# A change to a kernel

A Trainium2 kernel in Tile. Each change is traced through the code before it is run; then its result is given, and at the end why.

## The inputs

From the reference program:

~~~python
D_MODEL = 1024
BATCH = 1
SEQ = 1024
DEPTH = 2
DEC_BATCH = 1
DEC_SEQ = 2048
PAST_LEN = 128
N_EVEN = (DEPTH + 1) // 2
N_ODD = DEPTH // 2
EPS = 1e-6
F32 = jnp.float32
S5_WIDTH = D_MODEL // 2
S5_GROUP = 16
S5_GROUPS = S5_WIDTH // S5_GROUP
S5_STATE = 64
DT_MIN = 1e-3
DT_MAX = 1e-1
RW_WIDTH = D_MODEL // 2
RW_HEAD = 64
RW_HEADS = RW_WIDTH // RW_HEAD
RW_LORA_W = 64
RW_LORA_A = 64
RW_LN_EPS = 64e-5
RW_SHIFTED = 3 * RW_WIDTH + RW_LORA_W + RW_LORA_A
EVEN_IN = 2 * S5_WIDTH + RW_SHIFTED + RW_WIDTH
EVEN_MIX = S5_WIDTH + RW_WIDTH
AT_HEADS = 16
AT_KV_HEADS = 4
AT_GROUP = AT_HEADS // AT_KV_HEADS
AT_HEAD_DIM = D_MODEL // AT_HEADS
AT_WINDOW = 128
AT_BLOCK = 128
AT_WIDTH = AT_HEADS * AT_HEAD_DIM
AT_KV_WIDTH = AT_KV_HEADS * AT_HEAD_DIM
ODD_IN = 2 * AT_WIDTH + 2 * AT_KV_WIDTH
NEG_INF = -1e30
kernel_name = "hybrid_s5_rwkv7_swa_encoder"
~~~

The reference program's inputs, by name, type and shape:

~~~text
x_prompt: float32 [1, 1024, 1024]
x_sample: float32 [1, 2048, 1024]
ev_norm: float32 [1, 1024]
ev_w_in: float32 [1, 1024, 3200]
s5_a_re: float32 [1, 2, 32, 64]
s5_a_im: float32 [1, 2, 32, 64]
s5_log_dt: float32 [1, 2, 32]
s5_b_re: float32 [1, 2, 32, 64, 16]
s5_b_im: float32 [1, 2, 32, 64, 16]
s5_c_re: float32 [1, 2, 32, 16, 64]
s5_c_im: float32 [1, 2, 32, 16, 64]
s5_d: float32 [1, 512]
s5_glu_w: float32 [1, 512, 512]
s5_glu_b: float32 [1, 512]
rw_mu: float32 [1, 1664]
rw_w0: float32 [1, 2, 512]
rw_w_up: float32 [1, 2, 64, 512]
rw_a0: float32 [1, 512]
rw_a_up: float32 [1, 64, 512]
rw_k_k: float32 [1, 512]
rw_k_a: float32 [1, 512]
rw_r_k: float32 [1, 8, 64]
rw_ln_g: float32 [1, 512]
rw_ln_b: float32 [1, 512]
ev_w_out: float32 [1, 1024, 1024]
od_norm: float32 [1, 1024]
od_w_in: float32 [1, 1024, 2560]
at_q_norm: float32 [1, 64]
at_k_norm: float32 [1, 64]
at_sink: float32 [1, 16]
od_w_out: float32 [1, 1024, 1024]
~~~

## The kernel

This version passes the check below. Parts that the changes do not touch are left out, as marked.

~~~python
import itertools
import math
from bisect import insort
from collections import deque
from contextlib import ExitStack, contextmanager
import concourse.bass as bass
import concourse.tile as tile
from concourse import mybir
from concourse.masks import make_identity
F32 = mybir.dt.float32
F32R = mybir.dt.float32r
I32 = mybir.dt.int32
AF = mybir.ActivationFunctionType
ALU = mybir.AluOpType
PSUM = bass.MemoryType.PSUM
DRAM = bass.MemoryType.DRAM
MULT, ADD, SUB, MAX, MIN = ALU.mult, ALU.add, ALU.subtract, ALU.max, ALU.min
P = 128
# ... lines 19 to 30 left out
        self.need, self.at = need, t
# ... lines 32 to 36 left out
        self.at = max(self.at, t)
# ... lines 38 to 60 left out
class Plan:
# ... lines 62 to 80 left out
    def run(self):
        while self.tasks:
            best = {}
            for task in sorted(self.tasks, key=lambda x: x[0]):
# ... lines 85 to 91 left out
                if eng == "PE":
                    cost, cols = cost
# ... lines 94 to 122 left out
class Arena:
# ... lines 124 to 143 left out
    def find(free, size, grain):
# ... lines 145 to 160 left out
        (*_, r, a), lo, b = best
# ... lines 162 to 169 left out
    def tile(self, shape, dtype, name):
        if name not in self.made:
            self.made[name] = self.pool.tile(shape, dtype, name=name)
        return self.made[name]
class Asked:
    def __init__(self, root):
        self.root, self.list = root, []
    def take(self, size):
        self.list.append(size)
        return 0, 0, size
class Buffers:
    def __init__(self, arenas, bufs):
        self.arenas, self.bufs, self.rings = arenas, bufs, {}
    def tile(self, shape, dtype, name, bufs=None):
        ring = self.rings.setdefault(name, [0])
        n = bufs or self.bufs
        at = ring[0] % n
        ring[0] += 1
        size = math.prod(shape[1:])
        arena = self.arenas.get(dtype, self.arenas[F32])
        if size <= 64 and dtype != F32R:
            arena = self.arenas.get("small", arena)
        if len(ring) <= at + 1:
            ring.append((arena, *arena.take(size)))
        _, r, lo, hi = ring[at + 1]
        assert lo + size <= hi, name
        t = arena.root[r][:shape[0], lo:lo + size]
        if t.dtype != dtype:
            t = t.bitcast(dtype)
        if len(shape) == 2:
            return t
        dims = [f"d{i}" for i in range(1, len(shape))]
        return t.rearrange(f"p ({' '.join(dims)}) -> p {' '.join(dims)}", **dict(zip(dims, shape[1:])))
class Program:
# ... lines 204 to 207 left out
    def __init__(self, kern, st, groups):
        self.tc = tc = kern.tc
        nc = tc.nc
        self.ops, self.group, self.rank, self.seen, self.sums, self.pools = [], 0, 0, {}, {}, []
        self.tensor, self.scalar, self.vector = Engine(self, "PE", nc.tensor), Engine(self, "ACT", nc.scalar), Engine(self, "DVE", nc.vector)
# ... lines 213 to 216 left out
        with tc.tile_pool(name="dry", bufs=1) as pool, tc.tile_pool(name="dryp", bufs=1, space=PSUM) as psum:
            roots = [pool.tile([P, 16384], F32, name="dry")], [psum.tile([P, 512], F32, name="dry")]
            for _, *phases in groups:
# ... lines 220 to 222 left out
                asked.append([x.list for x in (*self.sbuf.values(), self.psum[F32])])
# ... lines 224 to 227 left out
        self.sbuf = {x: Arena([pool.tile([P, n or 1], F32R if x == F32R else F32, name=f"sb{i}")], 1, n) for i, (x, n) in enumerate(zip(self.sbuf, need))}
        pool = st.enter_context(tc.tile_pool(name="ps", bufs=1, space=PSUM))
# ... lines 230 to 235 left out
    def run(self, phases):
        self.pools = []
        with ExitStack() as st:
            for self.rank, phase in enumerate(phases):
                phase(st)
    @contextmanager
    def tile_pool(self, name, bufs=1, space=None):
        pool = Buffers(self.psum if space == PSUM else self.sbuf, bufs)
        self.pools.append(pool)
        yield pool
    def record(self, phases, slack):
# ... lines 247 to 251 left out
        at = [0.0] * len(n)
        for i in range(first, len(self.ops)):
            o = self.ops[i]
            r = o[3]
            at[r] += (0.99 / n[r]) if len(n) > 1 else 0.0
            self.ops[i] = o[:3] + (self.group + at[r], o[4], slack)
        for pool in self.pools:
            for ring in pool.rings.values():
                for arena, r, lo, hi in ring[1:]:
                    used = self.seen.get(arena.root[r].tensor.name, [])
                    arena.give(r, lo, hi, max((self.ops[i][3] + i * 1e-7 for q, _, i in used if q[2] < hi and lo < q[3]), default=-1.0))
# ... lines 263 to 276 left out
    @staticmethod
    def cost(eng, op, out, ins, a, k):
        n = max(math.prod(x.shape[1:]) for x in [out] + ins)
        if eng == "PE":
            if op == "transpose":
                return 0.055 if ins[0].dtype == F32R else 0.107
            m, n = (math.prod(x.shape[1:]) for x in ins[:2])
            return n / 2400 if ins[0].dtype == F32R else max(n / 600, m / 600 if n > 32 else m / 1200)
        column = sum(x.shape != out.shape and math.prod(x.shape[1:]) == 1 for x in ins)
# ... lines 286 to 291 stand in the diff
            if ALU.pow in a or ALU.pow in k.values():
                return 0.29 + 0.165 * n
            return 0.035 + n / 1200 if op in ("memset", "iota", "affine_select") else 0.147 + n * 0.0021
        return math.prod(out.shape) * 4 / 360e3
    def note(self, eng, op, fn, a, k):
        if self.dry:
            return
        isap = lambda x: hasattr(x, "tensor") and hasattr(x, "ap")
        outs = [k[n] for n in ("out", "accum_out") if isap(k.get(n))]
        rest = list(a)
        if "out" not in k:
            outs.insert(0, rest.pop(0))
        ins = [x for x in rest if isap(x)] + [x for n, x in k.items() if n not in ("out", "accum_out") and isap(x)]
        me = len(self.ops)
        deps = set()
        for x, write in [(x, False) for x in ins] + [(x, True) for x in outs]:
# ... lines 308 to 312 left out
            for o in old:
                q, w, at = o
                if (w or write) and at != me and q[0] < r[1] and r[0] < q[1] and q[2] < r[3] and r[2] < q[3]:
                    deps.add(at)
                    if write and r[0] <= q[0] and q[1] <= r[1] and r[2] <= q[2] and q[3] <= r[3]:
                        continue
                keep.append(o)
            keep.append((r, write, me))
# ... lines 321 to 326 left out
        self.ops.append((eng, self.cost(eng, op, outs[-1] if outs[-1] is not k.get("accum_out") else outs[0], ins, a, k), deps, self.rank, lambda: fn(*a, **k)))
    def put(self):
        ops = self.ops
        after = [[] for _ in ops]
        left = [0] * len(ops)
        early = [0.0] * len(ops)
        for i, (_, _, deps, *_) in enumerate(ops):
            left[i] = len(deps)
            for d in deps:
                after[d].append(i)
        clock = dict.fromkeys(("PE", "ACT", "DVE", "POOL", "SP"), 0.0)
        ready = {e: [] for e in clock}
        for i, o in enumerate(ops):
# ... lines 340 to 380 left out
class Kern:
# ... lines 382 to 395 left out
    NTW, ZL, RL = 1, 0.3, 3
    NTT, NRK = 1, 2
# ... lines 398 to 401 left out
    def __init__(self, tc, ins, outs, seg=512):
        self.tc, self.nc, self.ins, self.seg = tc, tc.nc, ins, seg
        self.seqs = [(ins["x_prompt"][0], outs[0][0]), (ins["x_sample"][0], outs[1][0])]
        self.L = [x.shape[0] for x, _ in self.seqs]
    def consts(self, cp):
        nc = self.nc
        self.ident = cp.tile([P, P], F32, name="ident")
        make_identity(nc, self.ident)
# ... lines 410 to 423 left out
    def dense_pools(self, st, hbufs, wbufs):
        tc = self.tc
        self.xp = st.enter_context(tc.tile_pool(name="xp", bufs=4))
        self.sm = st.enter_context(tc.tile_pool(name="sm", bufs=6))
        self.hp = st.enter_context(tc.tile_pool(name="hp", bufs=hbufs))
        self.wp = st.enter_context(tc.tile_pool(name="wp", bufs=wbufs))
        self.pst = st.enter_context(tc.tile_pool(name="pst", bufs=2, space=PSUM))
        self.psm = st.enter_context(tc.tile_pool(name="psm", bufs=4, space=PSUM))
    def norm_rows(self, xt, out):
# ... lines 433 to 436 left out
        rs = self.sm.tile([P, 1], F32, name="rs")
        nc.gpsimd.tensor_tensor(rs, ss, self.mhalf[:, 0:1], ALU.pow)
        nc.vector.tensor_scalar(out, xt, rs[:, 0:1], None, MULT)
    def normed_T(self, x_dram, t0, T, gain, keep=None):
        nc = self.nc
        groups = []
        for g0 in range(0, T, 512):
# ... lines 444 to 454 left out
            for k in range(KT):
                pt = self.pst.tile([P, 512], F32, name="pt")
# ... lines 457 to 473 left out
    def weight(self, w_cols, scale=1.0):
# ... lines 475 to 478 left out
        at = 0
# ... lines 480 to 484 left out
        nc.scalar.activation(hi, raw, AF.Copy, scale=scale)
# ... lines 486 to 496 left out
        ps = self.psm.tile([P, 512], F32, name="acc")
# ... lines 498 to 502 left out
    def spill_tiles(self, dp):
        self.sp = []
        for s, L in enumerate(self.L):
# ... lines 506 to 512 left out
            t["ys"] = [dp.tile([8, 16, 8, L // 8], F32, name=f"ys{s}_{p}") for p in range(4)]
# ... lines 514 to 538 left out
    def input_u(self, st):
        nc, tc = self.nc, self.tc
        W = self.ins["ev_w_in"][0]
        cp = st.enter_context(tc.tile_pool(name="iuc", bufs=1))
# ... lines 543 to 546 left out
        for s, L in enumerate(self.L):
            t = self.sp[s]
            for t0 in range(0, L, 1024):
                T = min(1024, L - t0)
                us = [op.tile([P, 8, min(1024, max(self.L)) // 8], F32, name=f"u{p}")[:, :, :T // 8] for p in range(4)]
# ... lines 552 to 576 left out
    def input_rkv(self, st):
        nc, ins, tc = self.nc, self.ins, self.tc
        W = ins["ev_w_in"][0]
        cp = st.enter_context(tc.tile_pool(name="p1c", bufs=1))
        col = lambda n, v: self.column(cp, v, n)
# ... lines 582 to 598 left out
        self.sm = st.enter_context(tc.tile_pool(name="sm", bufs=4))
        self.hp = st.enter_context(tc.tile_pool(name="hp", bufs=1))
        self.wp = st.enter_context(tc.tile_pool(name="wp", bufs=2))
# ... lines 602 to 605 left out
        psx = st.enter_context(tc.tile_pool(name="psx", bufs=2, space=PSUM))
        SEGW = min(max(self.L), self.seg) + (P if max(self.L) > self.seg else 0)
        for s, L in enumerate(self.L):
            t = self.sp[s]
            for t0 in range(0, L, self.seg):
                T = min(self.seg, L - t0)
# ... lines 612 to 619 left out
                def shifted(cb, bi, out):
# ... lines 621 to 634 left out
                    lr = op.tile([P, SEGW], F32, name="lr")
# ... lines 636 to 644 left out
                for p in range(4):
# ... lines 646 to 649 left out
                        pa = psx.tile([P, 512], F32, name="px")
# ... lines 651 to 655 left out
                    pss = psx.tile([P, 512], F32, name="px")
# ... lines 657 to 662 left out
                    rb = op.tile([P, SEGW], F32, name="lr")[:, :w]
                    nc.vector.tensor_copy(rb.rearrange("t (m c) -> t m c", c=64), ri.unsqueeze(2).broadcast_to([P, 2 * nt, 64]))
                    for c, n in chunks:
                        pr = psx.tile([P, 512], F32, name="px")
# ... lines 667 to 684 left out
                        pv = psx.tile([P, 512], F32, name="px")
# ... lines 686 to 688 left out
                        pn = psx.tile([P, 512], F32, name="px")
# ... lines 690 to 694 left out
    def gates(self, plan, st):
        nc, tc = self.nc, self.tc
        wp = st.enter_context(tc.tile_pool(name="gw", bufs=1))
        hp = st.enter_context(tc.tile_pool(name="gh", bufs=self.GH))
        zp = st.enter_context(tc.tile_pool(name="gz", bufs=2))
        pp = st.enter_context(tc.tile_pool(name="gp", bufs=2, space=PSUM))
        tiles = [(name, s, i) for name in ("zr", "zs") for s, L in enumerate(self.L) for i in range(L // P)]
        half = len(tiles) // 2
# ... lines 703 to 708 left out
        def weight(name, b, *waits):
            t = yield "SP", (1, 1.46), *waits
            W = self.ins["ev_w_zr"] if name == "zr" else self.ins["ev_w_in"][0][:, ZS0:ZS0 + 512]
            nc.sync.dma_start(w[:, :, P * b:P * b + P], W[:, P * b:P * b + P].rearrange("(k p) c -> p k c", p=P))
            ready[name, b].mark(t)
        def activation(n):
            name, s, i = tiles[n]
            t = yield "SP", (1, 1.46), hr
            h = hp.tile([P, KT, P], F32, name="h")
            nc.sync.dma_start(h, self.sp[s]["h"][i // 4][i % 4])
            acts[n] = h, hr.take()
            loaded[n].mark(t)
# ... lines 721 to 728 left out
        def store(name, s, i, ps, t, free):
            for m2 in (0, 2):
                t1 = yield "ACT", 0.27, t, zr
# ... lines 732 to 735 left out
                t1 = yield "DVE", 0.34, t1
# ... lines 737 to 739 left out
                t1 = yield "SP", (1, 0.37), t1 + self.ZL
# ... lines 741 to 799 left out
        def unit(n, s, t0, m2, ps, t, free):
            for e in range(2):
                m = m2 + e
                t1 = yield "ACT", 0.36, t, zr
# ... lines 804 to 808 left out
                t1 = yield "DVE", 0.34, t1
# ... lines 810 to 813 left out
                t1 = yield "SP", (1, 0.37), t1 + self.ZL
# ... lines 815 to 836 left out
        nc, ins = self.nc, self.ins
# ... lines 838 to 872 left out
    def rwkv(self, plan, st):
        tc, nc = self.tc, self.nc
        cp = st.enter_context(tc.tile_pool(name="p2c", bufs=1))
# ... lines 876 to 879 left out
        ip = st.enter_context(tc.tile_pool(name="ip", bufs=1))
# ... lines 881 to 883 left out
        py = st.enter_context(tc.tile_pool(name="py", bufs=2, space=PSUM))
        C = math.exp(-0.5) / 2
# ... lines 886 to 926 left out
        def decays():
            for h in every:
# ... lines 929 to 955 left out
                t1 = t
# ... lines 957 to 1066 left out
        def inverted():
            for win in windows:
# ... lines 1069 to 1083 left out
                for d in range(2):
                    t = yield "DVE", 0.4 if d == 0 else 0.6, t, ring_tt[d]
                    tt = ip.tile([P, 16, 32], F32, name=f"tt{d}", bufs=self.NTT)
# ... lines 1087 to 1113 left out
        def chain(hs):
            state = again = 0.0
            for h in hs:
# ... lines 1117 to 1119 left out
                for ci in range(4):
                    c2, c4 = ci // 2, nat(ci)
                    c1 = c4 % 2
# ... lines 1123 to 1135 left out
                    for j in range(2):
                        sys = h["sys"] - 16 * d + c2 * 4 + c1 * 2 + j
                        for q in range(4):
                            rows = slice(32 * q, 32 * q + 32)
                            nc.tensor.matmul(pu[rows, 2 + j, :], win["tt"][d][0][rows, sys, :], u1[rows, j, :], start=True, stop=True, tile_position=(32 * q, 32 * q))
                    win["tt"][d][1].mark(t)
                    t = yield "ACT", 0.64, t
                    for q in range(4):
                        rows = slice(32 * q, 32 * q + 32)
                        nc.scalar.copy(rt[rows, c1, 2 * q:2 * q + 2, :], pu[rows, 2:4])
                    plan.add(1, outputs(h, ci, c4, t, (ltfree, rtfree) if ci % 2 else ()))
                    nh = h if ci < 3 else h["next"]
                    if nh:
# ... lines 1149 to 1151 left out
                        for p in range(4):
                            nc.tensor.matmul(pu[0:64, 4 + p, :], lt[:, c1, 4 + p, 64:P], rt[:, c1, 4 + p, :], start=True, stop=True)
                            nc.tensor.matmul(pu[64:P, 4 + p, :], lt[:, c1, p, 64:P], rt[:, c1, p, :], start=True, stop=True)
# ... lines 1155 to 1157 left out
                        for o in range(2):
                            rows = slice(64 * o, 64 * o + 64)
                            nc.vector.tensor_tensor(nrt[rows, n4 % 2, 4 - 4 * o:8 - 4 * o, :], pu[rows, 4:8], nh["wc"][rows, :, n4:n4 + 1].broadcast_to([64, 4, 64]), MULT)
# ... lines 1161 to 1164 left out
        def outputs(h, ci, c4, t, frees):
            s, d, ti = h["s"], h["d"], h["ti"]
            c1, c2 = c4 % 2, ci // 2
# ... lines 1168 to 1170 left out
            pY = py.tile([P, 2, 64], F32, name="pY")
            for j in range(2):
                for q in range(4):
                    u = 2 * q + j
                    nc.tensor.matmul(pY[32 * q:32 * q + 32, j, :], lt[:, c1, u, 32:64], rt[:, c1, u, :], start=True, stop=True)
# ... lines 1176 to 1178 left out
            if ci == 0:
                h["y"] = ep.tile([P, 4, P], F32, name=f"ys{d}", bufs=1)
                h["y free"] = ring_ys[d].take()
            nc.scalar.copy(h["y"][:, c4, :], pY.rearrange("r j v -> r (j v)"))
            yfree.mark(t)
            if ci == 3:
                t = yield "SP", (4, 0.73), t + 2.0
                dst = self.sp[s]["y"][d][ti].rearrange("(n i) c -> i n c", i=32)
# ... lines 1187 to 1214 left out
    def accurate_exp(self, pool, x, name):
        nc = self.nc
        V = nc.vector
# ... lines 1218 to 1222 left out
        V.tensor_scalar(k, k, MAGIC, None, SUB)
        V.tensor_scalar(k, k, -126.0, 127.0, MAX, MIN)
        V.scalar_tensor_tensor(out=x, in0=k, scalar=-0.693145751953125, in1=x, op0=MULT, op1=ADD)
        V.scalar_tensor_tensor(out=x, in0=k, scalar=-1.4286068203094172e-06, in1=x, op0=MULT, op1=ADD)
# ... lines 1227 to 1237 left out
    def reduce_angle(self, pool, x, name):
        V = self.nc.vector
        k = pool.tile(list(x.shape), F32, name=f"{name}k")
        V.tensor_scalar(k, x, 1.0 / (2 * math.pi), MAGIC, MULT, ADD)
        V.tensor_scalar(k, k, MAGIC, None, SUB)
        for c in TWO_PI:
            V.scalar_tensor_tensor(out=x, in0=k, scalar=-c, in1=x, op0=MULT, op1=ADD)
        V.tensor_scalar(x, x, math.pi, -math.pi, MIN, MAX)
    def sincos(self, pool, x, name):
# ... lines 1247 to 1249 left out
        nc.scalar.activation(sn, x, AF.Sin)
        nc.vector.tensor_scalar(cs, x, -1.0, None, MULT)
        nc.vector.tensor_tensor(x, x, cs, MIN)
        nc.vector.tensor_scalar(x, x, math.pi / 2, None, ADD)
        nc.scalar.activation(cs, x, AF.Sin)
        return sn, cs
    def cmul(self, outr, outi, ar, ai, br, bi, t):
        V = self.nc.vector
        V.tensor_tensor(outr, ar, br, MULT)
        V.tensor_tensor(t, ai, bi, MULT)
        V.tensor_tensor(outr, outr, t, SUB)
        V.tensor_tensor(outi, ar, bi, MULT)
        V.tensor_tensor(t, ai, br, MULT)
        V.tensor_tensor(outi, outi, t, ADD)
    def s5_consts(self, st):
# ... lines 1265 to 1271 stand in the diff
        ar, ai, dt = sm("ar"), sm("ai"), sm("dt")
        nc.sync.dma_start(ar, ins["s5t_a_re"])
        nc.sync.dma_start(ai, ins["s5t_a_im"])
        for d in range(2):
            nc.sync.dma_start(dt[64 * d:64 * d + 64], ins["s5_log_dt"][0, d:d + 1].broadcast_to([64, G]))
        dt = self.accurate_exp(tp, dt, "e1")
        x, th = sm("x"), sm("th")
        V.tensor_tensor(x, ar, dt, MULT)
        V.tensor_tensor(th, ai, dt, MULT)
# ... lines 1281 to 1305 stand in the diff
        V.tensor_tensor(den, den, t2, ADD)
        V.reciprocal(den, den)
        nr, qr, qi = sm("nr"), sm("qr"), sm("qi")
        V.tensor_scalar(nr, lr, 1.0, None, SUB)
        V.tensor_tensor(qr, nr, ar, MULT)
        V.tensor_tensor(t2, li, ai, MULT)
        V.tensor_tensor(qr, qr, t2, ADD)
        V.tensor_tensor(qr, qr, den, MULT)
        V.tensor_tensor(qi, li, ar, MULT)
        V.tensor_tensor(t2, nr, ai, MULT)
        V.tensor_tensor(qi, qi, t2, SUB)
        V.tensor_tensor(qi, qi, den, MULT)
        b = [tp.tile([P, G, 16], F32, name=f"b{i}") for i in range(2)]
        self.bb = [cp.tile([P, G, 16], F32, name=f"bb{i}") for i in range(2)]
        self.cc = [cp.tile([P, G, 16], F32, name=f"cc{i}") for i in range(2)]
        for i, n in enumerate(("re", "im")):
            nc.sync.dma_start(b[i], ins[f"s5t_b_{n}"])
            nc.sync.dma_start(self.cc[i], ins[f"s5t_c_{n}"])
# ... lines 1324 to 1339 stand in the diff
        self.reduce_angle(tp, ph16, "ph")
# ... lines 1341 to 1347 stand in the diff
            V.tensor_tensor(lo, ph, hi, SUB)
            shp = [P, G, m]
            n_ = cnt[:, 0:m].unsqueeze(1).broadcast_to(shp)
            ang = tp.tile(shp, F32, name="ang")
            al = tp.tile(shp, F32, name="al")
            kk = tp.tile(shp, F32, name="kk")
            V.tensor_tensor(ang, n_, hi.unsqueeze(2).broadcast_to(shp), MULT)
            V.tensor_tensor(al, n_, lo.unsqueeze(2).broadcast_to(shp), MULT)
            V.tensor_scalar(kk, ang, 1.0 / (2 * math.pi), MAGIC, MULT, ADD)
            V.tensor_scalar(kk, kk, MAGIC, None, SUB)
            f = lambda a: a.rearrange("q g m -> q (g m)")
            V.scalar_tensor_tensor(out=f(ang), in0=f(kk), scalar=-TWO_PI[0], in1=f(ang), op0=MULT, op1=ADD)
            V.tensor_tensor(ang, ang, al, ADD)
# ... lines 1361 to 1414 stand in the diff
            cr, ci = (x[:, gs, :].unsqueeze(2).broadcast_to(shp) for x in self.cc)
            fl = lambda a: a.rearrange("q g t c -> q (g t c)")
            V.tensor_tensor(cw[0], pr, cr, MULT)
            V.tensor_tensor(t0, pi, ci, MULT)
            V.tensor_tensor(fl(cw[0]), fl(cw[0]), fl(t0), SUB)
# ... lines 1420 to 1508 stand in the diff
        for k, r in enumerate(rows):
            c = r.shape[-1]
            raw = tmp.tile([P, raw_tile[1]], F32, name=raw_tile[0][k % len(raw_tile[0])], bufs=raw_tile[2])[:, :c]
            nc.sync.dma_start(raw, r)
            hi = pool.tile([P, c], F32R, name=f"{name}h{k}")
            lo = pool.tile([P, c], F32R, name=f"{name}l{k}")
            nc.scalar.activation(hi, raw, AF.Copy, scale=scale)
            nc.vector.scalar_tensor_tensor(out=lo, in0=raw, scalar=scale, in1=f32(hi), op0=MULT, op1=SUB)
            his.append(hi)
            los.append(lo)
# ... lines 1519 to 1521 left out
    def project_rows(self, psp, lhs, w, cols, ps=None):
        nc = self.nc
        if ps is None:
            ps = psp.tile([P, 512], F32, name="acc")[:, :cols.stop - cols.start]
        kt = len(lhs)
        for k in range(kt):
            (ah, al), wh, wl = lhs[k], w[0][k][:, cols], w[1][k][:, cols]
# ... lines 1529 to 1532 left out
    def even_out(self, st):
        tc, nc, ins = self.tc, self.nc, self.ins
        cp = st.enter_context(tc.tile_pool(name="eoc", bufs=1))
# ... lines 1536 to 1544 left out
        yp = st.enter_context(tc.tile_pool(name="eoy", bufs=self.YF))
        sm = st.enter_context(tc.tile_pool(name="eos", bufs=4))
        psm = st.enter_context(tc.tile_pool(name="psm", bufs=4, space=PSUM))
        pst = st.enter_context(tc.tile_pool(name="pst", bufs=2, space=PSUM))
        for s, L in enumerate(self.L):
            t = self.sp[s]
            sizes = [self.T1] * (512 // self.T1) if s == 0 else []
            sizes += [512] * (L // 512 - (s == 0))
            for t0, TT in zip(itertools.accumulate([0] + sizes), sizes):
                mh = [mp.tile([P, 512], F32R, name=f"mh{k}")[:, :TT] for k in range(8)]
                ml = [mp.tile([P, 512], F32R, name=f"ml{k}")[:, :TT] for k in range(8)]
                zs, zr = (lp.tile([P, 4, 4, P], F32, name="z")[:, :TT // P] for _ in range(2))
                mix = [lp.tile([P, 4, 256], F32, name="mix") for _ in range(TT // 256)]
# ... lines 1558 to 1562 left out
                def emit(k, m):
                    nc.scalar.activation(mh[k], m, AF.Copy)
                    nc.vector.tensor_tensor(ml[k], m, f32(mh[k]), SUB)
# ... lines 1566 to 1575 left out
                for i in range(TT // P):
                    ti = t0 // P + i
                    yf = yp.tile([P, 8, 64], F32, name="yf")
                    yr = lp.tile([P, 8, 64], F32, name="yr", bufs=self.YR)
                    fl = lambda a: a.rearrange("t u v -> t (u v)")
                    nc.sync.dma_start(fl(yf), t["y"][0][ti])
                    nc.sync.dma_start(fl(yr), t["y"][1][ti])
                    nc.gpsimd.tensor_tensor(yf, yf, yr, ADD)
                    mean = sm.tile([P, 8], F32, name="mean")
                    nc.vector.tensor_reduce(mean, yf, mybir.AxisListType.X, ADD)
                    nc.vector.tensor_scalar(mean, mean, 1.0 / 64, None, MULT)
                    nc.gpsimd.tensor_tensor(yf, yf, mean.unsqueeze(2).broadcast_to([P, 8, 64]), SUB)
                    yq = lp.tile([P, 512], F32, name="bo").rearrange("t (u v) -> t u v", v=64)
                    nc.scalar.activation(yq, yf, AF.Square)
                    var = sm.tile([P, 8], F32, name="var")
# ... lines 1591 to 1593 left out
                    nc.vector.tensor_tensor(yf, yf, var.unsqueeze(2).broadcast_to([P, 8, 64]), MULT)
                    yn.append(fl(yf))
                for b in range(4):
                    pt = pst.tile([P, 512], F32, name="pt")[:, :TT]
                    for i, y in enumerate(yn):
                        nc.tensor.transpose(pt[:, i * P:(i + 1) * P], y[:, b * P:(b + 1) * P], self.ident)
                    bo = lp.tile([P, 512], F32, name="bo")[:, :TT]
                    nc.sync.dma_start(bo, t["bon"][2 * (b % 2):2 * (b % 2) + 2, 1 - b // 2, :, t0:t0 + TT])
                    nc.vector.scalar_tensor_tensor(out=bo, in0=pt, scalar=lng[:, b:b + 1], in1=bo, op0=MULT, op1=ADD)
# ... lines 1603 to 1607 left out
                for i in range(TT // P):
# ... lines 1609 to 1611 left out
                    for c in range(2):
                        cs = slice(512 * c, 512 * c + 512)
# ... lines 1614 to 1616 left out
    def odd_in(self, st):
        nc, ins, tc = self.nc, self.ins, self.tc
        W = ins["od_w_in"][0]
        cp = st.enter_context(tc.tile_pool(name="oic", bufs=1))
# ... lines 1621 to 1623 left out
        nc.sync.dma_start(gqk, ins["at_q_norm"][0:1].broadcast_to([P, 64]))
        nc.sync.dma_start(gk, ins["at_k_norm"][0:1].broadcast_to([P, 64]))
# ... lines 1626 to 1631 left out
        for s, L in enumerate(self.L):
            t = self.sp[s]
            for t0 in range(0, L, self.seg):
                T = min(self.seg, L - t0)
# ... lines 1636 to 1677 left out
    def attention(self, st):
        nc, ins, tc = self.nc, self.ins, self.tc
        V, Q = nc.vector, nc.gpsimd
        cp = st.enter_context(tc.tile_pool(name="atc", bufs=1))
        sink = cp.tile([P, 16], F32, name="sink")
        nc.sync.dma_start(sink, ins["at_sink"][0:1].broadcast_to([P, 16]))
        ident = cp.tile([P, P], F32R, name="ident")
# ... lines 1685 to 1687 left out
        hp = st.enter_context(tc.tile_pool(name="ath", bufs=16))
        sm = st.enter_context(tc.tile_pool(name="ats", bufs=6))
        pss = st.enter_context(tc.tile_pool(name="pss", bufs=self.B1, space=PSUM))
        pst = st.enter_context(tc.tile_pool(name="pst", bufs=self.B2, space=PSUM))
# ... lines 1692 to 1705 left out
        def keys(j):
# ... lines 1707 to 1719 left out
            for x, dst in ((0, khh), (1, kll)):
                pt = pst.tile([P, 512], F32R, name="pt")
# ... lines 1722 to 1726 left out
        def queries(j):
            s, i = blocks[j]
            qt = []
            for half in range(2):
# ... lines 1731 to 1736 left out
                for h4 in range(2):
                    pt = pst.tile([P, 512], F32R, name="pt")
# ... lines 1739 to 1744 left out
        Q.iota(rel, pattern=[[-1, 384]], base=128, channel_multiplier=1, allow_small_or_imprecise_dtypes=True)
# ... lines 1746 to 1750 left out
        def scores(j, kv, qts):
# ... lines 1752 to 1758 left out
            den, m, nm, es = (sm.tile([P, 4], F32, name=x) for x in ("den", "m", "nm", "es"))
# ... lines 1760 to 1762 left out
                ps = pss.tile([P, 384], F32, name="ps")
# ... lines 1764 to 1783 left out
        def values(j, kv, ss, first, nk):
            s, i = blocks[j]
            half, e = divmod(kv, 2)
# ... lines 1787 to 1794 left out
            for b in range(nk):
                pt = pst.tile([P, 512], F32, name="pt")
                for g in range(4):
                    nc.tensor.transpose(pt[:, g * P:(g + 1) * P], ss[g][:, b * P:(b + 1) * P], self.ident)
                ph = hp.tile([P, 512], F32R, name="ph", bufs=3)
# ... lines 1800 to 1861 left out
    def build(self):
        tc = self.tc
        with ExitStack() as root:
            cp = root.enter_context(tc.tile_pool(name="cp", bufs=1))
            dp = root.enter_context(tc.tile_pool(name="dp", bufs=1, space=DRAM))
            self.consts(cp)
            self.spill_tiles(dp)
            with tc.tile_pool(name="s5c", bufs=1) as pool:
# ... lines 1870 to 1893 left out
def kernel(**inputs):
# ... lines 1895 to 1898 left out
    ins = {n: nc.dram_tensor("in_" + n, a.shape, mybir.dt.from_np(a.dtype), kind="ExternalInput").ap() for n, a in arrays.items()}
# ... lines 1900 to 1904 left out
~~~

## The check

Each version is built for the chip and then run in the instruction-level simulator with its race detector on. The run must end, and the outputs must be finite and agree with the reference within bounds. A version can fail by a data race, a semaphore race, a deadlock, NaN or inf, wrong values, a read of memory that it has not written, or a refusal by the build. The simulator fills memory that was never written with NaN and refuses most reads of bytes that still belong to an earlier tile. Tile gives a tile its slot at its first write; tiles of one tag take their slots in the order in which the code first writes them, while other ready work may be reordered; a deadlock over slots is found when the kernel is built.

## Change 1, to the kernel above

~~~diff
--- before.py
+++ after.py
@@ -286,6 +286,8 @@
         if eng == "ACT":
             return 0.051 + n / 1200 + 0.043 * (ins[0].space != PSUM) + 0.093 * (column + ("accum_out" in k))
         if eng == "DVE":
+            if op == "tensor_tensor_scan":
+                return 0.067 + n / 455
             fast = op in ("tensor_copy", "tensor_scalar", "memset") and all(x.space != PSUM for x in [out] + ins)
             return 0.067 + n / (1920 if fast else 960) + 0.062 * (column > 0 or "accum_out" in k)
         if eng == "POOL":
@@ -1265,7 +1267,7 @@
         nc, ins = self.nc, self.ins
         cp = self.kept
         tp = st.enter_context(self.tc.tile_pool(name="s5t", bufs=1))
-        self.NA = (max(self.L) // 8 + 2 + 15) // 16
+        self.NA = (max(self.L) // 16 + 2 + 15) // 16
         V = nc.vector
         G = 32
         sm = lambda n, w=G: tp.tile([P, w], F32, name=n)
@@ -1281,25 +1283,24 @@
         mag = self.accurate_exp(tp, x, "e2")
         self.reduce_angle(tp, th, "th")
         phi = sm("phi")
-        V.tensor_scalar(phi, th, 8.0, None, MULT)
+        V.tensor_scalar(phi, th, 16.0, None, MULT)
         self.reduce_angle(tp, phi, "ph")
         sn, cs = self.sincos(tp, th, "th")
-        lr, li = sm("lr"), sm("li")
+        pt = [tp.tile([P, 18, G], F32, name=f"pt{i}") for i in range(2)]
+        tt = tp.tile([P, 8, G], F32, name="ptmp")
+        V.memset(pt[0][:, 0], 1.0)
+        V.memset(pt[1][:, 0], 0.0)
+        lr, li = (x[:, 1] for x in pt)
         V.tensor_tensor(lr, mag, cs, MULT)
         V.tensor_tensor(li, mag, sn, MULT)
-        pw = [cp.tile([P, G, 10], F32, name=f"pw{i}") for i in range(2)]
-        cur = [sm("pr0"), sm("pi0")]
-        V.memset(cur[0], 1.0)
-        V.memset(cur[1], 0.0)
-        tt = sm("ptmp")
-        for tau in range(10):
-            for i in range(2):
-                V.tensor_copy(pw[i][0:64, :, tau], cur[i][0:64])
-                V.tensor_copy(pw[i][64:P, :, 9 - tau], cur[i][64:P])
-            if tau < 9:
-                new = [sm(f"pr{tau % 2 + 1}"), sm(f"pi{tau % 2 + 1}")]
-                self.cmul(new[0], new[1], cur[0], cur[1], lr, li, tt)
-                cur = new
+        for n, m in ((1, 1), (2, 2), (4, 4), (8, 8), (16, 1)):
+            at, to = slice(1, 1 + m), slice(1 + n, 1 + n + m)
+            by = [x[:, n:n + 1].broadcast_to([P, m, G]) for x in pt]
+            self.cmul(pt[0][:, to], pt[1][:, to], pt[0][:, at], pt[1][:, at], *by, tt[:, :m])
+        pw = [cp.tile([P, G, 18], F32, name=f"pw{i}") for i in range(2)]
+        for i in range(2):
+            V.tensor_copy(pw[i][0:64].rearrange("q g t -> q t g"), pt[i][0:64])
+            V.tensor_copy(pw[i][64:P, :, ::-1].rearrange("q g t -> q t g"), pt[i][64:P])
         den, t2 = sm("den"), sm("t2")
         V.tensor_tensor(den, ar, ar, MULT)
         V.tensor_tensor(t2, ai, ai, MULT)
@@ -1324,16 +1325,11 @@
         t3 = tp.tile([P, G, 16], F32, name="t3")
         bc = lambda a: a.unsqueeze(2).broadcast_to([P, G, 16])
         self.cmul(self.bb[0], self.bb[1], bc(qr), bc(qi), b[0], b[1], t3)
-        self.bd = [[cp.tile([P, G, 16], F32, name=f"bd{d}{i}") for i in range(2)] for d in range(2)]
-        for d in range(2):
-            for i in range(2):
-                nc.gpsimd.memset(self.bd[d][i], 0.0)
-                V.tensor_copy(self.bd[d][i][64 * d:64 * d + 64], self.bb[i][64 * d:64 * d + 64])
         self.pw = pw
-        self.mag8 = cp.tile([P, G], F32, name="mag8")
-        V.tensor_tensor(self.mag8, mag, mag, MULT)
-        V.tensor_tensor(self.mag8, self.mag8, self.mag8, MULT)
-        V.tensor_tensor(self.mag8, self.mag8, self.mag8, MULT)
+        self.mag16 = cp.tile([P, G], F32, name="mag16")
+        V.tensor_tensor(self.mag16, mag, mag, MULT)
+        for _ in range(3):
+            V.tensor_tensor(self.mag16, self.mag16, self.mag16, MULT)
         V.tensor_scalar(phi[64:P], phi[64:P], -1.0, None, MULT)
         ph16 = sm("ph16")
         V.tensor_scalar(ph16, phi, 16.0, None, MULT)
@@ -1341,7 +1337,7 @@
         cnt = tp.tile([P, 32], F32, name="cnt")
         nc.gpsimd.iota(cnt, pattern=[[1, 32]], base=0, channel_multiplier=0, allow_small_or_imprecise_dtypes=True)
         self.rot = []
-        for nm, ph, m in (("ra", ph16, self.NA), ("rb", phi, 16)):
+        for nm, ph, m in (("rb", phi, 16), ("ra", ph16, self.NA)):
             hi = sm(nm + "h")
             lo = sm(nm + "l")
             V.tensor_scalar(hi, ph, 3.0 * 2 ** 11, 3.0 * 2 ** 11, ADD, SUB)
@@ -1361,54 +1357,53 @@
             for c in TWO_PI[1:]:
                 V.scalar_tensor_tensor(out=f(ang), in0=f(kk), scalar=-c, in1=f(ang), op0=MULT, op1=ADD)
             V.tensor_scalar(ang, ang, math.pi, -math.pi, MIN, MAX)
-            s_ = cp.tile(shp, F32, name=nm + "s")
-            c_ = cp.tile(shp, F32, name=nm + "c")
-            nc.scalar.activation(s_, ang, AF.Sin)
+            cs_ = cp.tile([P, G, 2, m], F32, name=nm)
+            nc.scalar.activation(cs_[:, :, 1], ang, AF.Sin)
             V.tensor_scalar(al, ang, -1.0, None, MULT)
             V.tensor_tensor(ang, ang, al, MIN)
             V.tensor_scalar(ang, ang, math.pi / 2, None, ADD)
-            nc.scalar.activation(c_, ang, AF.Sin)
-            self.rot.append((c_, s_))
-        self.ip = [cp.tile([P, G, 8], F32, name=f"ip{i}") for i in range(2)]
-        pr = [tp.tile([P, G, 8], F32, name=f"ipr{i}") for i in range(2)]
+            nc.scalar.activation(cs_[:, :, 0], ang, AF.Sin)
+            self.rot.insert(0, cs_)
+        nsc = cp.tile([P, G, 2, self.NA], F32, name="nsc")
+        nc.scalar.activation(nsc[:, :, 0], self.rot[0][:, :, 1], AF.Copy, scale=-1.0)
+        nc.scalar.copy(nsc[:, :, 1], self.rot[0][:, :, 0])
+        self.rot.append(nsc)
+        self.ip = [cp.tile([P, G, 16], F32, name=f"ip{i}") for i in range(2)]
+        pr = [tp.tile([P, G, 16], F32, name=f"ipr{i}") for i in range(2)]
         for i in range(2):
-            V.tensor_copy(pr[i][0:64], pw[i][0:64, :, 7::-1])
-            V.tensor_copy(pr[i][64:P], pw[i][64:P, :, 9:1:-1])
-        t8 = tp.tile([P, G, 8], F32, name="t8")
+            V.tensor_copy(pr[i][0:64], pw[i][0:64, :, 15::-1])
+            V.tensor_copy(pr[i][64:P], pw[i][64:P, :, 17:1:-1])
         e = [sm("er"), sm("ei")]
-        V.tensor_copy(e[0], self.rot[1][0][:, :, 1])
-        V.tensor_scalar(e[1][0:64], self.rot[1][1][0:64, :, 1], -1.0, None, MULT)
-        V.tensor_copy(e[1][64:P], self.rot[1][1][64:P, :, 1])
-        b8 = lambda a: a.unsqueeze(2).broadcast_to([P, G, 8])
-        self.cmul(self.ip[0], self.ip[1], b8(e[0]), b8(e[1]), pr[0], pr[1], t8)
-        dv = tp.tile([16, G], F32, name="dv")
-        nc.sync.dma_start(dv, ins["s5t_d"])
-        self.dd = cp.tile([16, G, 16], F32, name="dd")
-        V.tensor_tensor(self.dd, self.ident[0:16, 0:16].unsqueeze(1).broadcast_to([16, G, 16]), dv.unsqueeze(2).broadcast_to([16, G, 16]), MULT)
+        V.tensor_copy(e[0], self.rot[1][:, :, 0, 1])
+        V.tensor_scalar(e[1][0:64], self.rot[1][0:64, :, 1, 1], -1.0, None, MULT)
+        V.tensor_copy(e[1][64:P], self.rot[1][64:P, :, 1, 1])
+        self.cmul(self.ip[0], self.ip[1], bc(e[0]), bc(e[1]), pr[0], pr[1], t3)
+        self.dv = cp.tile([16, G], F32, name="dv")
+        nc.sync.dma_start(self.dv, ins["s5t_d"])
     def s5(self, st):
         tc, nc = self.tc, self.nc
         V, Q = nc.vector, nc.gpsimd
-        nb = [L // 8 for L in self.L]
+        nb = [L // 16 for L in self.L]
         col = [1, nb[0] + 3]
         W = nb[0] + nb[1] + 4
         assert nb[0] <= nb[1]
         W0, WT = nb[0] + 2, nb[0] + 2 + 16 * self.NA
         cp = st.enter_context(tc.tile_pool(name="s5l", bufs=1))
         wp = st.enter_context(tc.tile_pool(name="s5w", bufs=1))
-        gp = st.enter_context(tc.tile_pool(name="s5g", bufs=1))
+        gp = st.enter_context(tc.tile_pool(name="s5g", bufs=2))
         ps = st.enter_context(tc.tile_pool(name="s5p", bufs=1, space=PSUM))
         live = cp.tile([P, 2, W], F32, name="live")
         Q.memset(live, 1.0)
         for c in (0, nb[0] + 1, nb[0] + 2, W - 1):
             Q.memset(live[:, :, c:c + 1], 0.0)
-        us = [cp.tile([P, W], F32, name=f"u{i}") for i in range(2)]
-        gt = cp.tile([P, 2 * W + 2], F32, name="gt")
-        for x in (*us, gt):
+        us = [cp.tile([P, 2 * W], F32, name=f"u{i}") for i in range(2)]
+        gts = [cp.tile([P, 2 * W + 2], F32, name=f"gt{i}") for i in range(2)]
+        for x in (*us, *gts):
             Q.memset(x, 0.0)
         NG = 4
         for p in range(8):
             gs = slice(NG * p, NG * p + NG)
-            shp = [P, NG, 10, 16]
+            shp = [P, NG, 18, 16]
             cw = [wp.tile(shp, F32, name=f"cw{i}") for i in range(2)]
             t0 = wp.tile(shp, F32, name="t0")
             pr, pi = (x[:, gs, :].unsqueeze(3).broadcast_to(shp) for x in self.pw)
@@ -1420,89 +1415,82 @@
             V.tensor_tensor(cw[1], pr, ci, MULT)
             V.tensor_tensor(t0, pi, cr, MULT)
             V.scalar_tensor_tensor(out=fl(cw[1]), in0=fl(cw[1]), scalar=-1.0, in1=fl(t0), op0=MULT, op1=SUB)
-            shp = [P, NG, 8, 16]
+            shp = [P, NG, 16, 16]
             wr = [wp.tile(shp, F32, name=f"wi{i}") for i in range(2)]
-            t1 = wp.tile(shp, F32, name="t1")
+            t1 = t0[:, :, 0:16]
             ir, ii = (x[:, gs, :].unsqueeze(3).broadcast_to(shp) for x in self.ip)
             br, bi = (x[:, gs, :].unsqueeze(2).broadcast_to(shp) for x in self.bb)
             self.cmul(wr[0], wr[1], ir, ii, br, bi, t1)
-            strip = wp.tile([16, NG, 15, 16], F32, name="strip")
-            iw = wp.tile([P, NG, 2, P], F32, name="iw")
+            strip = wp.tile([16, NG, 31, 16], F32, name="strip")
+            iw = wp.tile([P, NG, 2, 2, P], F32, name="iw")
             for g in range(NG):
                 gg = NG * p + g
                 pk = ps.tile([P, 512], F32, name="pk")
                 c0, c1 = (cw[i][:, g].rearrange("q t c -> q (t c)") for i in range(2))
-                bd = [[self.bd[d][i][:, gg, :] for i in range(2)] for d in range(2)]
-                nc.tensor.matmul(pk[0:16, 0:128], bd[1][0], c0[:, 32:160], start=True, stop=False)
-                nc.tensor.matmul(pk[0:16, 0:128], bd[1][1], c1[:, 32:160], start=False, stop=False)
-                nc.tensor.matmul(pk[0:16, 112:128], bd[0][0], c0[:, 0:16], start=False, stop=False)
-                nc.tensor.matmul(pk[0:16, 112:128], bd[0][1], c1[:, 0:16], start=False, stop=True)
-                nc.tensor.matmul(pk[0:16, 128:240], bd[0][0], c0[:, 16:128], start=True, stop=False)
-                nc.tensor.matmul(pk[0:16, 128:240], bd[0][1], c1[:, 16:128], start=False, stop=True)
-                nc.scalar.copy(strip[:, g].rearrange("q t c -> q (t c)"), pk[0:16, 0:240])
-            for g in range(0, NG, 2):
+                half = lambda d, x: x[64 * d:64 * d + 64]
+                for o, d, cols in ((slice(0, 256), 1, slice(32, 288)), (slice(240, 256), 0, slice(0, 16)), (slice(256, 496), 0, slice(16, 256))):
+                    for i, c in enumerate((c0, c1)):
+                        nc.tensor.matmul(pk[0:16, o], half(d, self.bb[i][:, gg, :]), half(d, c[:, cols]), start=i == 0 and o.start != 240, stop=i == 1 and o.start != 0)
+                nc.scalar.copy(strip[:, g].rearrange("q t c -> q (t c)"), pk[0:16, 0:496])
+            for g in range(NG):
                 pt = ps.tile([P, 512], F32, name="pk")
+                for i in range(2):
+                    for h in range(2):
+                        nc.tensor.transpose(pt[:, (2 * i + h) * P:(2 * i + h + 1) * P], wr[i][:, g, 8 * h:8 * h + 8].rearrange("q j c -> q (j c)"), self.ident)
+                nc.scalar.copy(iw[:, g].rearrange("q i h c -> q (i h c)"), pt)
+            dd = wp.tile([16, NG, 16], F32, name="dd")
+            V.tensor_tensor(dd, self.ident[0:16, 0:16].unsqueeze(1).broadcast_to([16, NG, 16]), self.dv[:, gs].unsqueeze(2).broadcast_to([16, NG, 16]), MULT)
+            V.tensor_tensor(strip[:, :, 15, :], strip[:, :, 15, :], dd, ADD)
+            k0 = wp.tile([P, 2, NG, 2 * P], F32, name="k0")
+            for j in range(16):
+                nc.sync.dma_start(k0[16 * (j % 8):16 * (j % 8) + 16, j // 8], strip[:, :, 15 - j:31 - j, :].rearrange("c g t m -> c g (t m)"))
+            for g in range(NG):
+                gg = NG * p + g
+                u, gt = us[gg % 2], gts[gg % 2]
+                for s in range(2):
+                    nc.sync.dma_start(u[:, 2 * col[s]:2 * (col[s] + nb[s])], self.sp[s]["u"][gg // 8][gg % 8].rearrange("c j n -> j c n"))
+                uh = [u.rearrange("q (n h) -> q h n", h=2)[:, h] for h in range(2)]
+                m = [P, 2, self.NA, 16]
+                acs, nsc = (x[:, gg].unsqueeze(3).broadcast_to(m) for x in (self.rot[0], self.rot[2]))
+                bc_, bs = (self.rot[1][:, gg, i].unsqueeze(1).unsqueeze(1).broadcast_to(m) for i in range(2))
+                ph = gp.tile([P, 3, WT], F32, name="ph")
+                rot = ph[:, 1:3, W0:].rearrange("q i (a b) -> q i a b", b=16)
+                r1 = gp.tile(m, F32, name="r1", bufs=1)
+                Q.tensor_tensor(r1, nsc, bs, MULT)
+                V.tensor_tensor(rot, acs, bc_, MULT)
+                V.tensor_tensor(rot, rot, r1, ADD)
+                nc.scalar.copy(ph[:, 1:3, 0:W0], ph[:, 1:3, W0:2 * W0])
+                nc.scalar.activation(ph[:, 0, 0:W], ph[:, 2, 0:W], AF.Copy, scale=-1.0)
+                px = ps.tile([P, 512], F32, name="px", bufs=2)[:, :2 * W].rearrange("q (i w) -> q i w", i=2)
+                for i in range(2):
+                    for h in range(2):
+                        nc.tensor.matmul(px[:, i], iw[:, g, i, h], uh[h], start=h == 0, stop=h == 1)
+                x = gp.tile([P, 2, W], F32, name="x")
+                y = gp.tile([P, 2, W], F32, name="y", bufs=1)
+                V.tensor_tensor(x, px, ph[:, 1:2, 0:W].broadcast_to([P, 2, W]), MULT)
+                V.tensor_tensor(y, px, ph[:, 0::2, 0:W], MULT)
+                Q.tensor_tensor(x, x, y[:, ::-1], ADD)
+                xf = x.rearrange("q i w -> q (i w)")
+                m16 = gp.tile([P, 2 * W], F32, name="m16", bufs=1)
+                nc.scalar.activation(m16, live.rearrange("q i w -> q (i w)"), AF.Copy, scale=self.mag16[:, gg:gg + 1])
+                V.tensor_tensor_scan(gt[0:64, 2:2 * W + 2], m16[0:64], xf[0:64], 0.0, MULT, ADD)
+                V.tensor_tensor_scan(gt[64:P, 0:2 * W][:, ::-1], m16[64:P, ::-1], xf[64:P, ::-1], 0.0, MULT, ADD)
+                gr, gi = (a.unsqueeze(1).broadcast_to([P, 2, W]) for a in (gt[:, 1:W + 1], gt[:, W + 1:2 * W + 1]))
+                h = gp.tile([P, 2, W], F32, name="h")
+                h2 = gp.tile([P, 2, W], F32, name="h2", bufs=1)
+                V.tensor_tensor(h, gr, ph[:, 1:3, 0:W], MULT)
+                Q.tensor_tensor(h2, gi, ph[:, 0:2, 0:W], MULT)
+                V.tensor_tensor(h, h, h2, ADD)
+                py = ps.tile([P, 512], F32, name="py")[:, :2 * W].rearrange("q (h w) -> q h w", h=2)
                 for e in range(2):
                     for i in range(2):
-                        nc.tensor.transpose(pt[:, (2 * e + i) * P:(2 * e + i + 1) * P], wr[i][:, g + e].rearrange("q j c -> q (j c)"), self.ident)
-                nc.scalar.copy(iw[:, g:g + 2].rearrange("q g i c -> q (g i c)"), pt)
-            V.tensor_tensor(strip[:, :, 7, :], strip[:, :, 7, :], self.dd[:, gs], ADD)
-            k0 = wp.tile([P, NG, P], F32, name="k0")
-            for j in range(8):
-                nc.sync.dma_start(k0[16 * j:16 * j + 16].rearrange("c g m -> c g m"), strip[:, :, 7 - j:15 - j, :].rearrange("c g t m -> c g (t m)"))
-            for g in range(NG):
-                gg = NG * p + g
-                u = us[gg % 2]
+                        nc.tensor.matmul(py[:, e], k0[:, i, g, P * e:P * e + P], uh[i], start=i == 0, stop=False)
+                    for i in range(2):
+                        nc.tensor.matmul(py[:, e], cw[i][:, g, 1 + 8 * e:9 + 8 * e, :].rearrange("q t c -> q (t c)"), h[:, i], start=False, stop=i == 1)
+                yo = gp.tile([P, 2 * W], F32, name="yo", bufs=1)
+                nc.scalar.copy(yo.rearrange("q (w h) -> q h w", h=2), py)
                 for s in range(2):
-                    nc.sync.dma_start(u[:, col[s]:col[s] + nb[s]], self.sp[s]["u"][gg // 8][gg % 8].rearrange("c j n -> j c n"))
-                m = [P, self.NA, 16]
-                (ac, as_), (bc_, bs) = self.rot
-                ac, as_ = (x[:, gg, :].unsqueeze(2).broadcast_to(m) for x in (ac, as_))
-                bc_, bs = (x[:, gg, :].unsqueeze(1).broadcast_to(m) for x in (bc_, bs))
-                ph = gp.tile([P, 3, WT], F32, name="ph", bufs=2)
-                rc, rs = (ph[:, i, W0:].rearrange("q (a b) -> q a b", b=16) for i in (1, 2))
-                r1 = gp.tile(m, F32, name="r1")
-                r2 = gp.tile(m, F32, name="r2")
-                Q.tensor_tensor(r1, as_, bs, MULT)
-                V.tensor_tensor(rc, ac, bc_, MULT)
-                Q.tensor_tensor(r2, ac, bs, MULT)
-                V.tensor_tensor(rs, as_, bc_, MULT)
-                V.tensor_tensor(rc, rc, r1, SUB)
-                V.tensor_tensor(rs, rs, r2, ADD)
-                nc.scalar.copy(ph[:, 1:3, 0:W0], ph[:, 1:3, W0:2 * W0])
-                nc.scalar.activation(ph[:, 0, 0:W], ph[:, 2, 0:W], AF.Copy, scale=-1.0)
-                NS, C, S = (ph[:, i, 0:W] for i in range(3))
-                px = [ps.tile([P, 512], F32, name=f"px{i}") for i in range(2)]
-                for i in range(2):
-                    nc.tensor.matmul(px[i][:, :W], iw[:, g, i, :], u, start=True, stop=True)
-                xr, xi = px[0][:, :W], px[1][:, :W]
-                x = gp.tile([P, 2, W], F32, name="x")
-                y = gp.tile([P, 2, W], F32, name="y")
-                V.tensor_tensor(x[:, 0], xr, C, MULT)
-                V.tensor_tensor(y[:, 1], xr, NS, MULT)
-                V.tensor_tensor(x[:, 1], xi, C, MULT)
-                V.tensor_tensor(y[:, 0], xi, S, MULT)
-                xf, yf = (a.rearrange("q i w -> q (i w)") for a in (x, y))
-                Q.tensor_tensor(xf, xf, yf, ADD)
-                m8 = gp.tile([P, 2 * W], F32, name="m8")
-                nc.scalar.activation(m8, live.rearrange("q i w -> q (i w)"), AF.Copy, scale=self.mag8[:, gg:gg + 1])
-                V.tensor_tensor_scan(gt[0:64, 2:2 * W + 2], m8[0:64], xf[0:64], 0.0, MULT, ADD)
-                V.tensor_tensor_scan(gt[64:P, 0:2 * W][:, ::-1], m8[64:P, ::-1], xf[64:P, ::-1], 0.0, MULT, ADD)
-                gr, gi = (a.unsqueeze(1).broadcast_to([P, 2, W]) for a in (gt[:, 1:W + 1], gt[:, W + 1:2 * W + 1]))
-                h = gp.tile([P, 2, W], F32, name="h")
-                h2 = gp.tile([P, 2, W], F32, name="h2")
-                V.tensor_tensor(h, gr, ph[:, 1:3, 0:W], MULT)
-                Q.tensor_tensor(h2, gi, ph[:, 0:2, 0:W], MULT)
-                hf, h2f = (a.rearrange("q i w -> q (i w)") for a in (h, h2))
-                Q.tensor_tensor(hf, hf, h2f, ADD)
-                py = ps.tile([P, 512], F32, name="py")
-                nc.tensor.matmul(py[:, :W], k0[:, g, :], u, start=True, stop=False)
-                nc.tensor.matmul(py[:, :W], cw[0][:, g, 1:9, :].rearrange("q t c -> q (t c)"), h[:, 0], start=False, stop=False)
-                nc.tensor.matmul(py[:, :W], cw[1][:, g, 1:9, :].rearrange("q t c -> q (t c)"), h[:, 1], start=False, stop=True)
-                yo = gp.tile([P, W], F32, name="yo")
-                nc.scalar.copy(yo, py[:, :W])
-                for s in range(2):
-                    nc.sync.dma_start(self.sp[s]["ys"][gg // 8][gg % 8].rearrange("c j n -> j c n"), yo[:, col[s]:col[s] + nb[s]])
+                    nc.sync.dma_start(self.sp[s]["ys"][gg // 8][gg % 8].rearrange("c j n -> j c n"), yo[:, 2 * col[s]:2 * (col[s] + nb[s])])
     def load_rows(self, pool, tmp, rows, name, scale, raw_tile):
         nc = self.nc
         his, los = [], []
~~~

### Trace

1. The diff, hunk by hunk.
- `cost`: a time estimate for `tensor_tensor_scan`; no buffer.
- `NA`: from (256+17)//16 = 17 to (128+17)//16 = 9.
- Powers: `phi` = 16·th; `pt` [P,18,32] filled by doubling; `pw` grows to 18 entries.
- `bd` and its memsets removed; `mag8` becomes `mag16`.
- The rotation loop now runs "rb" before "ra" (tags `ang`, `al`, `kk`).
- `rot` tables pack cos and sin; new `nsc`; `ip` has 16 entries; `dv` is kept, `dd` moves into `s5`; `nb` = [64,128]; `us` [P,2W]; two `gts`; `cw` 18 taps.
- `s5` body: `pk` matmuls on 64-row halves; `iw`, `k0`, `strip` enlarged; `px` (bufs 2) and `py` each hold two groups in one bank.

2. Powers. Entry 0 is memset, entry 1 is `lr, li`. Trip (1,1) writes 2 from 1×1; (2,2) writes 3:5 from 1:3 × entry 2; (4,4) writes 5:9; (8,8) writes 9:17; (16,1) writes 17 from 1×16. Does any trip read an unwritten entry or its own output? Each `at` and `by` index is below 1+n, and `to` starts at 1+n. All 18 entries are written, and `tt[:, :m]` needs at most 8. `pw[0:64]` holds power τ, `pw[64:P]` power 17−τ. `mag16` is four squarings, power 16.

3. Rotation tables. `Buffers.tile` sizes a ring slot by its first request and asserts `lo + size <= hi`. "rb" asks 32×16 first, "ra" then 32×9, which fits. `insert(0, cs_)` twice gives [ra, rb]; `nsc` = [−sin a, cos a] is index 2. In `s5`, `r1` = [−as·bs, ac·bs] and `rot` = [ac·bc, as·bc]; the sum is cos and sin of a+b, matching the removed `rc`, `rs`. `e` reads `rot[1]` at index 1, the "rb" table. `ip` takes powers 15..0 forward and `17:1:-1`, powers 0..15, backward; `t3` [P,32,16] has the shape `cmul` needs.

4. Widths. `col` = [1,67], W = 196, W0 = 66, WT = 66+144 = 210 ≥ 196. `ph[:, 1:3, 66:132]` is written by `rot` before the copy to 0:66; `ph[:, 0, 0:196]` follows. The loads fill `u` columns 2:130 and 134:390, that is 128 and 256 columns, equal to L//8. The gap columns come from `Q.memset`. 2W = 392 ≤ 512, and PSUM use is pk 1 + px 2 + py 1 = 4 banks, the earlier count. SBUF grows by some tens of KiB (`k0` 2 to 8 KiB, `iw` 4 to 8 KiB, `cw` and `t0` 2560 to 4608 bytes each) while `bd` goes; the total cannot be formed from the printed lines.

5. Values of `strip`. Columns 0:256 take taps 2..17 of the backward half, powers 15..0; columns 240:256 add forward power 0; columns 256:496 take forward powers 1..15. Slot 15 is lag 0 and receives `dd`, written from `self.dv` just before. `k0` for j=0 reads 15:31, j=8 reads 7:23 into `k0[0:16, 1]`, j=15 reads 0:16. Output t reads slot 15−j+t, lag t−j. All 128 partitions × 2 halves are written.

6. Flags on `pk`. The six matmuls are: 0:256 start, 0:256 neither, 240:256 neither, 240:256 stop, 256:496 start, 256:496 stop. Does the second start damage the first group? It clears bits, not data, and comes after the fourth matmul closed the group. In this order the sums are right.

7. Row tiles on `pk`. Before, `bd[d][i]` was zero-padded to 128 partitions, so all six matmuls used the whole array. Now `half(1, ...)` puts both operands at partitions 64:128 and `half(0, ...)` at 0:64. The Trainium skill, "TensorE: Matmul & The Clock Gate", says the row position follows the operands' start partition, and that matmuls in distinct row groups run concurrently, starting a few nanoseconds apart. So matmuls 1 and 2 sit on row tile 64, matmuls 3 to 6 on row tile 0. Each is legal alone: both operands start at the same partition. All six write `pk[0:16, ...]`, one bank and quadrant 0.

8. Is matmul 3 kept apart from matmul 2? Matmul 2 writes columns 0:256 from row tile 64 in fp32; matmul 3, next on TensorE, accumulates into 240:256 from row tile 0, the same bytes. The Trainium skill, "PSUM — Partial Sum Buffer", states that different row tiles cannot access one bank at the same time, that software must synchronise them, and that such writes to one bank × quadrant raise the collision error or give wrong sums. In-order start and end does not keep them from overlapping. No instruction stands between the two, no printed line adds a semaphore, and Tile gives two TensorE instructions queue order only. The tiled matmuls in `chain` differ: each row tile writes `pu[rows, ...]`, its own quadrant. The conflict stands at p=0, g=0 and on all 32 trips.

9. Groups in `px` and `py`. `px[:, 0]` takes h=0 start, h=1 stop, then `px[:, 1]` starts. `py[:, 0]` takes four matmuls, stop on the last, then `py[:, 1]` starts. All have 128 rows, so no row tiles meet. In written order no start falls inside an open group. The `k0` matmuls of e=1 are ready before `h` exists; the lines of `note` that decide whether they may move ahead are left out.

10. Elementwise stage. `x` = [xr·C, xi·C], `y` = [xr·NS, xi·S], and `y[:, ::-1]` adds xi·S to the real part and xr·NS to the imaginary part, as the removed lines did. Each VectorE op has at most one PSUM input; GpSimd touches only SBUF tiles `x`, `y`, `r1`, `h2`. On a reversed middle dimension for GpSimd the Trainium skill does not say. The scans leave `gt[0:64, 0:2]` and `gt[64:P, 392:394]` to the memset, which now covers both `gts`. `cw` taps 1+8e give forward power t+1 and backward 16−t. `yo` interleaves (w h), the layout of `u`, and the store takes the same columns.

11. Weighing. Indices, shapes, flags and first writes close. One fault is certain on every schedule: adjacent matmuls from row tiles 64 and 0 write one bank × quadrant, even the same columns 240:256, with only queue order between them. It is met at the first `pk` of `s5`, ahead of the possible reordering in `py`. The forecast is a PSUM bank conflict reported as a data race.

Verdict before the run: it fails with a data race (chance of passing: 25 in 100).

### Result

The version failed with a data race.

~~~text
PsumBankConflict: PSUM bank conflict (core 0): PE WRITE(ps4_1728) and the earlier PE WRITE(ps4_1728) both use PSUM bank 4, partitions 0-31, and nothing orders them: the earlier instruction is PE instruction #772 and engine PE is only synchronized with PE instructions through #768. PSUM collision: two Tensor Engine matmuls from different row tiles (stationary operands at SBUF partitions 64 and 0, tiling mode 64x32) write the same PSUM bank quadrant (partitions 0-15 and 0-15) without ordering. The PE array runs different row tiles of one tiling mode concurrently; on trn2 this is NRT error 1004 (PSUM_COLLISION) at 4 or more fp32 columns per matmul and silently wrong sums at 1-2 columns.
Prior Instruction I-1789 :  PE Matmult wait:S[DVE_49]>=290 out=[dt.float32@ps4_1728_set:[[512, 16], [1, 256]]] in=[dt.float32@sb1_1719_set+2186986:[[33878, 64], [1, 256]], dt.float32@bb1_348_set+32768:[[512, 64], [1, 16]]] start_tensor_calc=False stop_tensor_calc=False tile_size=(64, 32) tile_position=(64, 0) 
Current Instruction I-1791 :  PE Matmult out=[dt.float32@ps4_1728_set+240:[[512, 16], [1, 16]]] in=[dt.float32@sb1_1719_set+17610:[[33878, 64], [1, 16]], dt.float32@bb0_347_set:[[512, 64], [1, 16]]] start_tensor_calc=False stop_tensor_calc=False tile_size=(64, 32) tile_position=(0, 0) 
~~~

## Trying a fix

Steps 7 and 8 found it. In `ps4_1728`, I-1789 is matmul 2 (tile_position (64, 0), 256 columns) and I-1791 matmul 3 (tile_position (0, 0), offset 240). The earlier write is PE #772, while PE is synchronised only through #768.

~~~diff
--- before.py
+++ after.py
@@ -1429,8 +1429,13 @@
                 c0, c1 = (cw[i][:, g].rearrange("q t c -> q (t c)") for i in range(2))
                 half = lambda d, x: x[64 * d:64 * d + 64]
-                for o, d, cols in ((slice(0, 256), 1, slice(32, 288)), (slice(240, 256), 0, slice(0, 16)), (slice(256, 496), 0, slice(16, 256))):
+                sg = strip[:, g].rearrange("q t c -> q (t c)")
+                for d, cols in ((0, slice(0, 256)), (1, slice(32, 288))):
                     for i, c in enumerate((c0, c1)):
-                        nc.tensor.matmul(pk[0:16, o], half(d, self.bb[i][:, gg, :]), half(d, c[:, cols]), start=i == 0 and o.start != 240, stop=i == 1 and o.start != 0)
-                nc.scalar.copy(strip[:, g].rearrange("q t c -> q (t c)"), pk[0:16, 0:496])
+                        nc.tensor.matmul(pk[0:16, 0:256], half(d, self.bb[i][:, gg, :]), half(d, c[:, cols]), start=i == 0, stop=i == 1)
+                    if d == 0:
+                        nc.scalar.copy(sg[:, 240:496], pk[0:16, 0:256])
+                    else:
+                        V.tensor_copy(sg[:, 0:240], pk[0:16, 0:240])
+                        V.tensor_tensor(sg[:, 240:256], sg[:, 240:256], pk[0:16, 240:256], ADD)
             for g in range(NG):
                 pt = ps.tile([P, 512], F32, name="pk")
~~~

Each half now fills the same `pk` columns 0:256 and is read out before the other half writes, so a wait on ScalarE or VectorE separates the row tiles, also between trips. The lag-0 sum moves to `strip`, columns 240:256; no tile or bank is added. The remaining risk is a fault hidden so far: the `k0` matmuls of e=1 in `py` may be moved ahead of `h`, clearing the bits of e=0, or the enlarged `s5` fails elsewhere. Chance of passing: 72 in 100.

The patched version passed the check.

The run confirms the cure: the row tiles no longer meet in `pk`, and the forecast's risk in `py` did not show. The patched version was not run on a chip. It keeps the 64-row halves and gives up the single readout of `pk`: the second half waits for the first half's copy, and VectorE does the lag-0 sum. Giving each half a PSUM tile in a bank of its own would also separate their writes; that was not run.

## Why change 1 failed

The deciding rule is in the Trainium skill, "PSUM — Partial Sum Buffer": different row tiles of one tiling mode must not write one bank × quadrant without synchronisation. Queue order does not supply it. Before the change, the overlapping columns 0:128 and 112:128 were safe because `bd[d][i]` spanned 128 partitions, so no row tiles arose. A chip would be harmed: by the message and that page, four or more fp32 columns raise error 1004, and these writes have 256 and 16 (not run).

The trace in hindsight. Steps 7 and 8 decided it, and they hold but for "the whole array" in step 7: with 16 stationary columns the old matmuls spanned all rows of the array, not all columns. Step 4 is off: its growth of "some tens of KiB" sets only the loss of `bd` against what grows. W falls from 388 to 196, so `live`, `ph`, `y` and `h2` shrink, and the printed shapes of the `s5` and kept tiles add up to roughly 5 KiB more per partition. This has no part in the failure. Step 4 left the SBUF total unformed; the run reached the simulator, so the build found space. Steps 9 and 10 left open the order of the `py` matmuls and `y[:, ::-1]` on GpSimd. The patched version keeps those lines unchanged and passed, so neither fails the check. Step 8's "all 32 trips" follows from the loops; the message shows one pair. Step 10's list of tiles for GpSimd is incomplete: it also reads `nsc`, `rot[1]`, `gt` and `ph`, all in SBUF.

To carry over. When matmuls take partition slices as operands, for instance in place of zero-padded 128-row ones, list each matmul's row tile (operand start partition) against its PSUM bank and quadrant. Two row tiles of one tiling mode writing one bank × quadrant can collide unless a wait or an explicit drain puts the second write after the first has completed.
